# A change to a kernel

A Trainium2 kernel in Tile for eight cores. Each change is traced through the code before it is run; then its result is given, and at the end why.

## The inputs

From the reference program:

~~~python
D_MODEL = 2048
BATCH = 1
SEQ = 256
DEPTH = 1
CTX_LEN = 256
GRID_W = 64
GLA_HEADS = 4
GLA_V_WIDTH = D_MODEL // 2
GLA_K_WIDTH = GLA_V_WIDTH // 2
GLA_HEAD_K = GLA_K_WIDTH // GLA_HEADS
GLA_HEAD_V = GLA_V_WIDTH // GLA_HEADS
GLA_GATE_RANK = 16
GLA_GATE_TEMP = 16.0
GLA_CHUNK = 64
HY_WIDTH = D_MODEL // 2
HY_EMB_DIM = 33
HY_FILTER_HIDDEN = 64
HY_N_INNER = 2
HY_FAST_DECAY = 0.3
HY_SLOW_DECAY = 1.5
HY_DECAY_TARGET = 1e-2
FFN_HIDDEN = ((8 * D_MODEL // 3 + 255) // 256) * 256
NORM_EPS = 1e-6
IN_SIZES = (GLA_K_WIDTH, GLA_K_WIDTH, GLA_V_WIDTH, GLA_GATE_RANK, GLA_GATE_RANK,
            GLA_V_WIDTH, 3 * HY_WIDTH, 2 * D_MODEL)
IN_WIDTH = sum(IN_SIZES)
IN_OFFSETS = tuple(sum(IN_SIZES[:i + 1]) for i in range(len(IN_SIZES) - 1))
CTX_COL_START = IN_SIZES[0]
CTX_COL_END = sum(IN_SIZES[:5])
kernel_name = "hybrid_gla_hyena_dit_layer"
~~~

The reference program's inputs, by name, type and shape, before any split over the cores:

~~~text
x: bfloat16 [1, 256, 2048]
c: bfloat16 [1, 2048]
ctx: bfloat16 [1, 256, 2048]
c_ctx: bfloat16 [2048]
w_ada: bfloat16 [1, 2048, 12288]
b_ada: bfloat16 [1, 12288]
norm_pre_mix: bfloat16 [1, 2048]
norm_post_mix: bfloat16 [1, 2048]
norm_pre_ffn: bfloat16 [1, 2048]
norm_post_ffn: bfloat16 [1, 2048]
w_in: bfloat16 [1, 2048, 10272]
gla_wg_f: bfloat16 [1, 16, 512]
gla_bg_f: bfloat16 [1, 512]
gla_wg_b: bfloat16 [1, 16, 512]
gla_bg_b: bfloat16 [1, 512]
gla_norm: bfloat16 [1, 256]
hy_short_w: bfloat16 [1, 3, 3072]
hy_short_b: bfloat16 [1, 3072]
hy_emb_w: bfloat16 [1, 33, 64]
hy_emb_b: bfloat16 [1, 64]
hy_mlp_w: bfloat16 [1, 2, 64, 64]
hy_mlp_b: bfloat16 [1, 2, 64]
hy_freq: bfloat16 [1, 3, 64]
hy_out_w: bfloat16 [1, 64, 2048]
hy_skip: bfloat16 [1, 1024]
p_gla: bfloat16 [1, 1024, 2048]
p_hy: bfloat16 [1, 1024, 2048]
w_out: bfloat16 [1, 2048, 2048]
ffn_gate: bfloat16 [1, 2048, 5632]
ffn_up: bfloat16 [1, 2048, 5632]
ffn_down: bfloat16 [1, 5632, 2048]
~~~

## The kernel

This version passes the check below. Parts that the changes do not touch are left out, as marked.

~~~python
import math
import ml_dtypes
import numpy as np
from concourse import bass, mybir
AF = mybir.ActivationFunctionType
OP = mybir.AluOpType
BF = mybir.dt.bfloat16
F32 = mybir.dt.float32
EPS = 1e-6
RING = ("core_a", "core_b", "hbm")
def input_shard_spec():
    return {
        "p_gla": (None, None, RING),
        "p_hy": (None, None, RING),
        "w_out": (None, RING, None),
        "ffn_gate": (None, None, RING),
        "ffn_up": (None, None, RING),
        "ffn_down": (None, RING, None),
    }
CB_ID, CB_ONE, CB_C, CB_S, CB_ST = 0, 128, 256, 768, 1280
CB_MF, CB_MB, CB_3F, CB_3B, CB_LF, CB_LB = 1792, 2048, 2304, 2432, 2560, 2688
CB_N = 2816
# ... lines 23 to 52 left out
def const_f32():
    cf = np.zeros((128, 16), np.float32)
# ... lines 55 to 57 left out
    cf[0, 2] = 0.0
# ... lines 59 to 63 left out
    cf[0, 8] = 1.0 / 512
    return cf
def const_z():
    L = 256
    t = np.linspace(0.0, 1.0, L, dtype=np.float32)[:, None]
    w = (2.0 * math.pi / L) * np.arange(L, dtype=np.float32)[:, None]
    fr = np.linspace(1e-4, 15, 16, dtype=np.float32)[None, :]
    z = np.concatenate([t, np.cos(fr * w), -np.sin(fr * w)], axis=-1)
    return np.ascontiguousarray(z.T.astype(np.float32))
def const_delta():
    return np.abs(np.linspace(math.log(0.3) / 1e-2, math.log(1.5) / 1e-2, 1024, dtype=np.float32)).reshape(1, 1024)
def kernel(tc, ins, outs):
    nc = tc.nc
    V, A, G, T, S = nc.vector, nc.scalar, nc.gpsimd, nc.tensor, nc.sync
    groups = [list(range(8))]
    with (
# ... lines 80 to 84 left out
        tc.sbuf_pool(name="b1", bufs=14) as b1p,
        tc.sbuf_pool(name="sn", bufs=2) as snp,
        tc.psum_pool(name="ps", bufs=8) as ps,
        tc.manual_schedule(engines={mybir.EngineType.Activation}),
    ):
        def P(shape, dt=F32, name="pt"):
            return ps.tile(shape, dt, tag="pt", name=name)
        def W():
            return wp.tile([128, 16, 256], BF, tag="w8", name="w8")
        def Q(name):
            return qp.tile([128, 5632], BF, tag="q", name=name)
        def X(name):
            return xp.tile([128, 2048], BF, tag="x", name=name)
        def B1(shape, dt=BF, name="b1"):
            return b1p.tile(shape, dt, tag="b", name=name)
        def T2(shape, dt=F32, name="t2"):
            return t2p.tile(shape, dt, tag="t", name=name)
        queued = []
        def bulk(out, in_, depth=3):
            i = S.dma_start(out=out, in_=in_)
            if len(queued) >= depth:
                tc.add_manual_dep(i.ins, queued[-depth].ins.name,
                                  mybir.DependencyInfo(mybir.DependencyClass.Sync, mybir.DependencyReason.DATA),
                                  reason="few bulk loads in flight")
            queued.append(i)
        def wload(src):
            t = W()
            for k in (0, 8):
                bulk(t[:, k:k + 8, :], src[:, k:k + 8, :])
            return t
        r0 = sb.tile([128, 8, 8], F32, name="r0")
        r0b = sb.tile([128, 8, 8], F32, name="r0b")
        rx = sb.tile([128, 8, 512], BF, name="rx")
        rc = sb.tile([128, 8, 512], BF, name="rc")
        r1 = sb.tile([128, 8, 512], BF, name="r1")
        def halves(t):
            f = t[:].rearrange("p a b -> p (a b)")
            return [f[:, a * 2048:(a + 1) * 2048].rearrange("p (s n) -> p s n", s=8) for a in range(2)]
        r2, r3, r5 = halves(rc), halves(rx), halves(r1)
        r4 = r2
        with tc.collective(replica_groups=groups, sems=14, shared_outs=[r0[:], r0b[:], rx[:], rc[:], r1[:]]) as cc:
            sems = iter(cc.sems)
            def allgather(dst, src):
                k = next(sems)
                n = cc.remote_dma_broadcast_einops(dst, src, remote_sem=k, repeat="R p f -> S p R f")
                cc.wait_inc(k, n, acquire=[dst])
            def alltoall(dst, src):
                k = next(sems)
                n = cc.remote_dma_broadcast_einops(dst, src, remote_sem=k, rearrange="R p S f -> S p R f")
                cc.wait_inc(k, n, acquire=[dst])
            cst = sb.tile([32, 128], BF, name="cst")
            A.dma_start(out=cst[0:16, :], in_=ins["c"][0].rearrange("(r d) -> r d", d=128))
            A.dma_start(out=cst[16:32, :], in_=ins["c_ctx"][:].rearrange("(r d) -> r d", d=128))
            cbt = nc.inline_tensor(const_bf16(), name="cb_tab")
            cb = sb.tile([128, CB_N], BF, name="cb")
# ... lines 140 to 142 left out
            hyw = sb.tile([64, 64 * 3], BF, name="hyw")
            hyr = sb.tile([8, 64], BF, name="hyr")
            cf = sb.tile([128, 16], F32, name="cf")
            zt = sb.tile([33, 256], F32, name="zt")
# ... lines 147 to 160 left out
            wi = ins["w_in"][0].rearrange("(k p) n -> p k n", p=128)
            def load_ada(j):
                return wload(wa[:, :, bass.ds(spid * 256 + j * 2048, 256)])
            ada = {0: load_ada(0), 1: load_ada(1)}
            rows = lambda ap: ap.rearrange("(r d) -> r d", d=128)
            va = sb.tile([32, 128], BF, name="va")
            vst = sb.tile([128, 128], BF, name="vst")
# ... lines 168 to 170 left out
            wlr = sb.tile([128, 16, 32], BF, name="wlr")
# ... lines 172 to 188 left out
            epst = sb.tile([128, 1], F32, name="epst")
# ... lines 190 to 193 left out
            cT = sb.tile([128, 16, 2], BF, name="cT")
# ... lines 195 to 197 left out
            rs = sb.tile([64, 4], F32, name="rs")
# ... lines 199 to 213 left out
            hywf = sb.tile([64, 192], F32, name="hywf")
# ... lines 215 to 218 left out
            hbf = sb.tile([64, 8], F32, name="hbf")
            V.tensor_copy(hbf[:, 0:6], pb[:, 0:6])
            hprev = zt
            MAGIC = 12582912.0
            def mlp(i, hprev):
# ... lines 224 to 232 left out
                hnext = T2([64, 256]) if i < 2 else sb.tile([64, 256], BF, name="hd2")
# ... lines 234 to 240 left out
            vta = sb.tile([128, 28], F32, name="vta")
            V.tensor_copy(vta[:], pva[:])
            pm = P([128, 8])
            m0 = sb.tile([128, 8], F32, name="m0")
# ... lines 245 to 260 left out
            wg = sb.tile([33, 256], BF, name="wg")
# ... lines 262 to 265 left out
            outw = sb.tile([64, 512], BF, name="outw")
            G.dma_start(out=outw[:].rearrange("p (a n) -> p a n", a=2), in_=ins["hy_out_w"][0].rearrange("k (a n) -> k a n", a=2)[:, :, bass.ds(gh * 256, 256)])
            delta = sb.tile([128, 256], F32, name="delta")
# ... lines 269 to 271 left out
            hmask = sb.tile([128, 1], BF, name="hmask")
# ... lines 273 to 275 left out
            def warm(n):
                pt = P([128, 512])
                for _ in range(n):
                    T.matmul(pt[:], lhsT=ident, rhs=ada[0][:, 0:2, :].rearrange("p a b -> p (a b)"), start=True, stop=True)
# ... lines 280 to 282 left out
            vt = sb.tile([128, 76], F32, name="vt")
# ... lines 284 to 287 left out
            x2 = sb.tile([128, 16, 32], F32, name="x2")
            V.tensor_copy(x2[:], pxm[:])
            r0v = r0[:].rearrange("p s (j k c) -> p j c s k", j=2, k=2)
            amod = sb.tile([128, 2, 16], F32, name="amod")
            smod = sb.tile([128, 2, 16], F32, name="smod")
# ... lines 293 to 299 left out
            fw = [ins[k][0].rearrange("(k p) n -> p k n", p=128) for k in ("ffn_gate", "ffn_up")]
            def load_ffn(g, a):
                t = Q("wgu")[:].rearrange("p (k n) -> p k n", k=16)
                for k in (0, 8):
                    bulk(t[:, k:k + 8, :], fw[a][:, k:k + 8, g * 352:(g + 1) * 352])
                return t
            wgu = [[load_ffn(0, 0), load_ffn(0, 1)], None]
            def modulate(dst, src, c):
                v = src[:].rearrange("p s (k a t) -> p k a s t", k=16, a=2)
                for k in range(16):
                    o = dst[:, k, :].rearrange("p (a s t) -> p a s t", a=2, s=8)
                    if c == 1 and k % 3 == 1:
                        G.tensor_scalar(o, v[:, k], amod[:, c, k:k + 1], smod[:, c, k:k + 1], OP.mult, OP.add)
                    elif k % 3 == 2:
                        A.activation(o, v[:, k], AF.Identity, scale=amod[:, c, k:k + 1], bias=smod[:, c, k:k + 1])
                    else:
                        V.tensor_scalar(o, v[:, k], amod[:, c, k:k + 1], smod[:, c, k:k + 1], OP.mult, OP.add)
# ... lines 317 to 319 left out
            lr_tok = sb.tile([128, 4, 32], BF, name="lr_tok")
            def lr_z(first, h):
                pz = P([128, 64])
                for t in range(2):
                    for k in range(16):
                        T.matmul(pz[:, t * 32:t * 32 + 32], lhsT=h[:, k, t * 128:(t + 1) * 128], rhs=wlr[:, k, :], start=k == 0, stop=k == 15)
                V.tensor_copy(lr_tok[:, first:first + 2, :], pz[:].rearrange("p (t n) -> p t n", t=2))
            def gates_in(first, lrT):
                pl = P([32, 256], BF)
                for t in range(2):
                    T.transpose(pl[:, t * 128:(t + 1) * 128], lr_tok[:, first + t, :], ident)
                V.tensor_copy(lrT[0:32, :], pl[:])
            def gates_out(la, lrT):
                pg = P([128, 512])
                for t in range(2):
                    T.matmul(pg[:, t * 256:(t + 1) * 256], lhsT=lrT[:, t * 128:(t + 1) * 128], rhs=wg[:], start=True, stop=True)
                ab = T2([128, 512])
                A.activation(ab[:], pg[:], AF.Abs)
                A.activation(ab[:], ab[:], AF.Exp, scale=-1.0)
                A.activation(ab[:], ab[:], AF.Ln, bias=1.0)
                V.scalar_tensor_tensor(la[:].rearrange("p a b -> p (a b)"), pg[:], 0.0, ab[:], OP.min, OP.subtract)
            la_x = B1([128, 2, 256])
            la_c = B1([128, 2, 256])
            lrT_x = sb.tile([33, 256], BF, name="lrT_x")
            lrT_c = sb.tile([33, 256], BF, name="lrT_c")
            G.memset(lrT_x[:], 1.0)
            G.memset(lrT_c[:], 1.0)
            def ztile(w, c0, out):
                for k in range(16):
                    T.matmul(out, lhsT=w[:, k, c0:c0 + 128], rhs=hx[:, k, :], start=k == 0, stop=k == 15)
            def conv(dst, src, part, i):
                w = lambda tap: vt[:, 50 + tap * 6 + part * 2 + i:51 + tap * 6 + part * 2 + i]
                A.activation(dst, src, AF.Identity, scale=w(1), bias=vt[:, 68 + 2 * part + i:69 + 2 * part + i])
                d3 = dst.rearrange("p (r t) -> p r t", t=64)
                s3 = src.rearrange("p (r t) -> p r t", t=64)
                V.scalar_tensor_tensor(d3[:, :, 1:64], s3[:, :, 0:63], w(0), d3[:, :, 1:64], OP.mult, OP.add)
                V.scalar_tensor_tensor(d3[:, :, 0:63], s3[:, :, 1:64], w(2), d3[:, :, 0:63], OP.mult, OP.add)
            def sigmoid(dst, src, shape):
                tmp = T2(shape)
                A.activation(tmp[:], src, AF.Exp, scale=-1.0)
                A.activation(tmp[:], tmp[:], AF.Ln, bias=1.0)
                A.activation(dst, tmp[:], AF.Exp, scale=-1.0)
            v_tok = sb.tile([128, 2, 256], BF, name="v_tok")
            v_c = B1([128, 2, 256])
            k_c = sb.tile([128, 2, 128], BF, name="k_c")
            def v_z(h, dst, t):
                pz = P([128, 256])
                for k in range(16):
                    T.matmul(pz[:], lhsT=h[:, k, t * 128:(t + 1) * 128], rhs=w1[:, k, :], start=k == 0, stop=k == 15)
                A.copy(dst[:, t, :], pz[:])
            def k_z(t):
                pz = P([128, 128])
                for k in range(16):
                    T.matmul(pz[:], lhsT=hc[:, k, t * 128:(t + 1) * 128], rhs=w0[:, k, 128:256], start=k == 0, stop=k == 15)
                A.copy(k_c[:, t, :], pz[:])
            qs = sb.tile([128, 256], BF, name="qs")
            kb = sb.tile([128, 256], BF, name="kb")
            cv21 = X("cv21")[:].bitcast(F32).rearrange("p (a i t) -> p a i t", a=2, i=2)
            lr_z(0, hx)
            modulate(hc, rc, 1)
            v_z(hx, v_tok, 0)
            gates_in(0, lrT_x)
            v_z(hx, v_tok, 1)
            gates_out(la_x, lrT_x)
            lr_z(2, hc)
# ... lines 385 to 398 left out
            eb = [sb.tile([128, 256], BF, name=f"eb{d}") for d in range(2)]
# ... lines 400 to 413 left out
            kst = sb.tile([128, 4, 128], BF, name="kst")
# ... lines 415 to 417 left out
            for d in range(2):
                for lst, a, b, nm in ((qd, qs, eq, "qd"), (kd, kb, ek, "kd"), (qb, qs, eb, "qb")):
                    t = sb.tile([128, 256], BF, name=f"{nm}{d}") if nm == "qb" else B1([128, 256])
# ... lines 421 to 425 left out
            for d in range(2):
                tri = cb[:, (CB_LF, CB_LB)[d]:(CB_LF, CB_LB)[d] + 128]
                far = 0 if d == 0 else 1
                for t in range(2):
                    o = pw[:, d * 2 + t, :]
                    lac = lambda tt: la_c[:, tt, d * 128:(d + 1) * 128]
                    T.matmul(o, lhsT=tri, rhs=lac(t), start=True, stop=t != far)
                    if t == far:
                        T.matmul(o, lhsT=ones, rhs=lac(1 - t), start=False, stop=True)
            ew = B1([128, 4, 128])
            A.activation(ew[:], pw[:], AF.Exp, scale=1.0 / 16)
            ztile(w2, 128, pz2[:, 1, :])
            sT = sb.tile([128, 4, 128], BF, name="sT")
            G.memset(sT[:], 0.0)
# ... lines 440 to 443 left out
            for d in range(2):
                m = cb[:, (CB_MF, CB_MB)[d] + 128:(CB_MF, CB_MB)[d] + 256]
                for t in range(2):
                    V.copy_predicated(sT[:, 2 * d + t, :], m.bitcast(mybir.dt.uint16), psc[:, 2 * d + t, :])
            for i in range(2):
                conv(cv21[:, 1, i, :], pz2[:, i, :], 1, i)
            u = B1([128, 2, 256])
            G.tensor_tensor(u[:], cv21[:, 0], cv21[:, 1], OP.mult)
            k_z(0)
            k_z(1)
            kw = B1([128, 4, 128])
            for d in range(2):
                V.tensor_tensor(kw[:, 2 * d:2 * d + 2, :], k_c[:], ew[:, 2 * d:2 * d + 2, :], OP.mult)
            dec = T2([128, 2, 256])
            for i in range(2):
                A.activation(dec[:, i, :], delta[:], AF.Exp, scale=cf[:, i:i + 1])
            hs = B1([128, 2, 256])
            hd = B1([128, 2, 256])
            for i in range(2):
                ph = P([128, 512])
                T.matmul(ph[:], lhsT=hprev[:, i * 128:(i + 1) * 128], rhs=outw[:], start=True, stop=True)
                hfs = T2([128, 256])
                V.tensor_tensor(hfs[:], ph[:, 0:256], dec[:, i, :], OP.mult)
                hbs = T2([128, 256])
                V.scalar_tensor_tensor(hbs[:], ph[:, 256:512], cf[:, 2 + i:3 + i], dec[:, i, :], OP.mult, OP.mult)
                G.tensor_tensor(hs[:, i, :], hbs[:], hfs[:], OP.add)
                G.tensor_tensor(hd[:, i, :], hbs[:], hfs[:], OP.subtract)
            v_z(hc, v_c, 0)
            v_z(hc, v_c, 1)
            ps0 = P([128, 2, 256])
            for d in range(2):
                for t in range(2):
                    T.matmul(ps0[:, d, :], lhsT=kw[:, 2 * d + t, :], rhs=v_c[:, t, :], start=t == 0, stop=t == 1)
            state = [[None] * 4, [None] * 4]
            order = [[0, 1, 2, 3], [3, 2, 1, 0]]
            for d in range(2):
                t = sb.tile([128, 256], BF, name=f"st{d}0")
                V.tensor_copy(t[:], ps0[:, d, :])
                state[d][order[d][0]] = t
            for n in range(3):
                for d in range(2):
                    c, nx = order[d][n], order[d][n + 1]
                    r = (c % 2) * 64
                    pkv = P([128, 256])
                    T.matmul(pkv[:], lhsT=kst[r:r + 64, 2 * d + c // 2, :], rhs=v_tok[r:r + 64, c // 2, :], start=True, stop=True)
                    last = c * 64 + (63 if d == 0 else 0)
                    t = sb.tile([128, 256], BF, name=f"st{d}{n + 1}")
                    V.scalar_tensor_tensor(t[:], state[d][c][:], eb[d][:, last:last + 1], pkv[:], OP.mult, OP.add)
                    state[d][nx] = t
            pu = P([128, 2, 256], BF)
            for t in range(2):
                for i in range(2):
                    T.transpose(pu[:, t, i * 128:(i + 1) * 128], u[:, i, t * 128:(t + 1) * 128], ident)
            uT = B1([128, 2, 256])
            V.tensor_copy(uT[:], pu[:])
            sg = T2([128, 2, 256])
            sigmoid(sg[:], pz2[:], [128, 2, 256])
            for dv in range(2):
                V.scalar_tensor_tensor(sg[:, dv, :], pz2[:, dv, :], vt[:, 48 + dv:49 + dv], sg[:, dv, :], OP.mult, OP.mult)
            ur = B1([128, 2, 256])
            vi = B1([128, 2, 256])
            for dst, tab in ((ur, Ct), (vi, Sp)):
                pf = P([128, 2, 256])
                for f in range(2):
                    for i in range(2):
                        T.matmul(pf[:, f, :], lhsT=tab[:, i, f * 128:(f + 1) * 128], rhs=uT[:, i, :], start=i == 0, stop=i == 1)
                A.copy(dst[:], pf[:])
            po = P([128, 2, 256])
            for dv in range(2):
                for t in range(2):
                    o = po[:, dv, t * 128:(t + 1) * 128]
                    vv = v_tok[:, t, dv * 128:(dv + 1) * 128]
                    T.matmul(o, lhsT=vv, rhs=sT[:, t, :], start=True, stop=False)
                    T.matmul(o, lhsT=vv, rhs=sT[:, 2 + t, :], start=False, stop=False)
                    for c in (2 * t, 2 * t + 1):
                        for d in range(2):
                            T.matmul(po[:, dv, c * 64:(c + 1) * 64], lhsT=state[d][c][:, dv * 128:(dv + 1) * 128], rhs=qb[d][:, c * 64:(c + 1) * 64],
                                     start=False, stop=(c == 2 * t + 1 and d == 1))
            fa = sb.tile([128, 2, 256], BF, name="fa")
            fb = sb.tile([128, 2, 256], BF, name="fb")
            fc = sb.tile([128, 2, 256], BF, name="fc")
            for f in range(2):
                pf = P([128, 2, 256])
                for i in range(2):
                    T.matmul(pf[:, 0, :], lhsT=Ct[:, i, f * 128:(f + 1) * 128], rhs=hs[:, i, :], start=i == 0, stop=i == 1)
                for i in range(2):
                    T.matmul(pf[:, 1, :], lhsT=Sp[:, i, f * 128:(f + 1) * 128], rhs=hd[:, i, :], start=i == 0, stop=i == 1)
                A.mul(fa[:, f, :], pf[:, 0, :], cf[:, 4 + f:5 + f])
                V.tensor_scalar(fc[:, f, :], pf[:, 0, :], cf[:, 6 + f:7 + f], None, OP.mult)
                A.mul(fb[:, f, :], pf[:, 1, :], cf[:, 6 + f:7 + f])
            pf = P([128, 256])
            for i in range(2):
                T.matmul(pf[:], lhsT=Sp[:, i, 0:128], rhs=hs[:, i, :], start=i == 0, stop=i == 1)
            V.scalar_tensor_tensor(fc[:, 0, :], pf[:], cf[:, 8:9], fc[:, 0, :], OP.mult, OP.add)
            y4 = X("y4")[:].rearrange("p (a f t) -> p a f t", a=4, f=2)
            V.tensor_tensor(y4[:, 0], ur[:], fa[:], OP.mult)
            V.tensor_tensor(y4[:, 1], vi[:], fb[:], OP.mult)
            V.tensor_tensor(y4[:, 0], y4[:, 0], y4[:, 1], OP.add)
            V.tensor_tensor(y4[:, 2], vi[:], fc[:], OP.mult)
            V.tensor_tensor(y4[:, 3], ur[:], fb[:], OP.mult)
            V.tensor_tensor(y4[:, 2], y4[:, 2], y4[:, 3], OP.subtract)
            osq = B1([128, 2, 256])
            A.activation(osq[:], po[:], AF.Square)
            V.tensor_tensor(sg[:], sg[:], po[:], OP.mult)
            cv0 = X("cv0")[:, 0:1024].bitcast(F32).rearrange("p (i t) -> p i t", i=2)
            px = P([128, 2, 256], BF)
            for i in range(2):
                for t in range(2):
                    T.transpose(px[:, i, t * 128:(t + 1) * 128], v_tok[:, t, i * 128:(i + 1) * 128], ident)
            for i in range(2):
                conv(cv0[:, i, :], px[:, i, :], 0, i)
            py = P([128, 2, 256])
            for i in range(2):
                for n, (src, tab) in enumerate(((0, Ct), (2, St))):
                    for f in range(2):
                        T.matmul(py[:, i, :], lhsT=y4[:, src, f, i * 128:(i + 1) * 128], rhs=tab[:, f, :], start=n == 0 and f == 0, stop=n == 1 and f == 1)
            pn = P([128, 256])
            for dv in range(2):
                T.matmul(pn[:], lhsT=ones, rhs=osq[:, dv, :], start=dv == 0, stop=dv == 1)
            rn = B1([128, 256], F32)
            A.activation(rn[:], pn[:], AF.Ln, scale=1.0 / 256, bias=epst[:])
            A.activation(rn[:], rn[:], AF.Exp, scale=-0.5)
            yh = B1([128, 2, 256])
            for i in range(2):
                V.scalar_tensor_tensor(cv21[:, 0, i, :], u[:, i, :], vt[:, 74 + i:75 + i], py[:, i, :], OP.mult, OP.add)
            V.tensor_tensor(yh[:], cv21[:, 0], cv0, OP.mult)
            s1 = sb.tile([128, 2, 256], BF, name="s1")
            V.tensor_tensor(s1[:], sg[:], rn[:].unsqueeze(1).broadcast_to([128, 2, 256]), OP.mult)
            V.copy_predicated(s1[:].rearrange("p a b -> p (a b)"), hmask[:].bitcast(mybir.dt.uint16).broadcast_to([128, 512]), yh[:].rearrange("p a b -> p (a b)"))
            allgather(r1[:], s1[:].rearrange("p a b -> p (a b)"))
            for j in range(3, 5):
                ada[j] = load_ada(j)
            wo = W()
            wov = wo[:].rearrange("p a b -> p (a b)").rearrange("p (k n) -> p k n", k=2)
            wos = ins["w_out"][0].rearrange("(k p) n -> p k n", p=128)
            for k in range(2):
                bulk(wov[:, k, :], wos[:, k, :])
            wgu[1] = [load_ffn(1, 0), load_ffn(1, 1)]
            kn = (128, 128, 96, 128, 128, 96)
            ko = (0, 128, 256, 352, 480, 608)
            wd = []
# ... lines 585 to 587 left out
                    n = kn[k + i]
                    bulk(t[0:n, i, :], ins["ffn_down"][0, ko[k + i]:ko[k + i] + n, :])
                wd.append(t)
            ada[5] = load_ada(5)
            m1 = sb.tile([128, 8], F32, name="m1")
            md = sb.tile([128, 4, 16], F32, name="md")
            mdv = lambda a: md[:, a, :].rearrange("p (s k) -> p s k", k=2)
            vv2 = lambda a: vt[:, a:a + 16].rearrange("p (s k) -> p s k", k=2)
            rbv = r0b[:].rearrange("p s (j k) -> p j s k", j=4)
            def mod2(js):
                pm2 = P([128, 8])
                lo, hi = (js[0] - 2) * 2, (js[-1] - 1) * 2
                for j in js:
                    for h in range(2):
                        c0 = (j - 2) * 2 + h
                        for k in range(16):
                            T.matmul(pm2[:, c0:c0 + 1], lhsT=ada[j][:, k, h * 128:(h + 1) * 128], rhs=cT[:, k, 0:1], start=k == 0, stop=k == 15)
                V.tensor_tensor(m1[:, lo:hi], pm2[:, lo:hi], vta[:, 20 + lo:20 + hi], OP.add)
                allgather(r0b[:, :, lo:hi], m1[:, lo:hi])
            r1v = r1[:].rearrange("p s (a t) -> p s a t", a=2)
            def merge(a):
                tk = slice(a * 128, (a + 1) * 128)
                gate = []
                for i in range(2):
                    pg = P([128, 2, 128])
                    for q in range(2):
                        for k in range(16):
                            T.matmul(pg[:, q, :], lhsT=wm[i][:, k, q * 128:(q + 1) * 128], rhs=hx[:, k, tk], start=k == 0, stop=k == 15)
                    t = sb.tile([128, 2, 128], BF, name=f"gate{a}{i}")
                    sigmoid(t[:], pg[:], [128, 2, 128])
                    gate.append(t)
                return gate
            def project(a, gate):
                tk = slice(a * 128, (a + 1) * 128)
                for i in (1, 0):
                    pa = P([128, 2, 128])
                    for q in range(2):
                        for k in range(8):
                            T.matmul(pa[:, q, :], lhsT=wpj[:, 8 * i + k, q * 128:(q + 1) * 128], rhs=r1v[:, 4 * i + k // 2, k % 2, tk], start=k == 0, stop=k == 7)
                    V.tensor_tensor(gate[i][:], gate[i][:], pa[:], OP.mult)
                mg = B1([128, 2, 128])
                V.tensor_tensor(mg[:], gate[0][:], gate[1][:], OP.add)
                return mg
            def reduce_out(rhs, lhs, nk, dst, between=None):
                snd = snp.tile([128, 8, 16, 16], BF, tag="snd", name="snd")
                for c in range(0, 16, 4):
                    pt = P([128, 4, 128])
                    for i in range(4):
                        for k in range(nk):
                            T.matmul(pt[:, i, :], lhsT=lhs(k, c + i), rhs=rhs(k), start=k == 0, stop=k == nk - 1)
                    o = snd[:, :, c:c + 4, :].rearrange("p s c t -> p c s t")
                    i_ = pt[:].rearrange("p c (s t) -> p c s t", s=8)
                    if c == 4 and between:
                        between()
                    if c % 8 == 0:
                        V.tensor_copy(o, i_)
                    else:
                        A.copy(o, i_)
                alltoall(dst, snd[:].rearrange("p s c t -> p s (c t)"))
            def reduce_in(r):
                pt = P([128, 256])
                for s in range(8):
                    T.matmul(pt[:], lhsT=ident, rhs=r[:, s, :], start=s == 0, stop=s == 7)
                return pt[:].rearrange("p (c t) -> p c t", c=16)
            def rstd(src):
                sq = B1([128, 16, 16])
                A.activation(sq[:], src, AF.Square)
                pt = P([128, 16])
                for k in range(16):
                    T.matmul(pt[:], lhsT=ones, rhs=sq[:, k, :], start=k == 0, stop=k == 15)
                r = T2([128, 16])
                A.activation(r[:], pt[:], AF.Ln, scale=1.0 / 2048, bias=epst[:])
                A.activation(r[:], r[:], AF.Exp, scale=-0.5)
                return r[:].unsqueeze(1).broadcast_to([128, 16, 16])
            bc = lambda a: md[:, a, :].unsqueeze(2).broadcast_to([128, 16, 16])
            def mid(a):
                xa = x2[:, :, a * 16:(a + 1) * 16]
                py = reduce_in(r2[a])
                yield
                ra = rstd(py)
                t1 = T2([128, 16, 16])
                V.tensor_tensor(t1[:], py, bc(0), OP.mult)
                V.tensor_tensor(t1[:], t1[:], ra, OP.mult)
                V.tensor_tensor(xa, xa, t1[:], OP.add)
                yield
                rb = rstd(xa)
                t2 = T2([128, 16, 16])
                V.tensor_tensor(t2[:], xa, bc(2), OP.mult)
                V.tensor_tensor(t2[:], t2[:], rb, OP.mult)
                h2 = B1([128, 16, 16])
                V.tensor_tensor(h2[:], t2[:], bc(1), OP.add)
                allgather(r3[a], h2[:].rearrange("p c t -> p (c t)"))
            act = [[sb.tile([128, 3, 128], BF, name=f"act{a}{g}") for g in range(2)] for a in range(2)]
            def gate_up(a, g):
                r3v = r3[a].rearrange("p s (c t) -> p c s t", c=16)
                for m in range(3):
                    n = 128 if m < 2 else 96
                    pt = P([128, 2, 128])
                    for i in range(2):
                        for k in range(16):
                            T.matmul(pt[0:n, i, :], lhsT=wgu[g][i][:, k, m * 128:m * 128 + n], rhs=r3v[:, k], start=k == 0, stop=k == 15)
                    sil = T2([128, 128])
                    A.activation(sil[0:n, :], pt[0:n, 0, :], AF.Silu)
                    V.tensor_tensor(act[a][g][0:n, m, :], sil[0:n, :], pt[0:n, 1, :], OP.mult)
            def down(a):
                reduce_out(lambda k: act[a][k // 3][0:kn[k], k % 3, :], lambda k, c: wd[k // 2][0:kn[k], k % 2, c * 128:(c + 1) * 128], 6, r4[a])
            def last(a):
                xa = x2[:, :, a * 16:(a + 1) * 16]
                py = reduce_in(r4[a])
                ra = rstd(py)
                t1 = T2([128, 16, 16])
                V.tensor_tensor(t1[:], py, bc(3), OP.mult)
                V.tensor_tensor(t1[:], t1[:], ra, OP.mult)
                ob = B1([128, 2, 128])
                V.tensor_tensor(ob[:].rearrange("p g (t c) -> p c g t", c=8), xa.rearrange("p (c g) t -> p c g t", g=2),
                                t1[:].rearrange("p (c g) t -> p c g t", g=2), OP.add)
                po = P([128, 2, 128], BF)
                for g in range(2):
                    T.transpose(po[:, g, :], ob[:, g, :], ident)
                so = B1([128, 2, 128])
                V.tensor_copy(so[:], po[:])
                allgather(r5[a], so[:].rearrange("p g d -> p (g d)"))
            def store(a):
                ov = outs[0][0, a * 128:(a + 1) * 128, :].rearrange("(s t) (c n) -> (t c) s n", s=8, c=8)
                (S, A)[a].dma_start(out=ov, in_=r5[a])
            gate_a = merge(0)
            mod2((2, 3, 4))
            V.tensor_tensor(mdv(0), rbv[:, 0], vv2(0), OP.mult)
            V.tensor_copy(mdv(1), rbv[:, 1])
            V.scalar_tensor_tensor(mdv(2), rbv[:, 2], 1.0, vv2(16), OP.add, OP.mult)
            outp = lambda a, gate: (lambda m: reduce_out(lambda k: m[:, k, :], lambda k, c: wov[:, k, c * 128:(c + 1) * 128], 2, r2[a]))(project(a, gate))
            outp(0, gate_a)
            gate_b = merge(1)
            m0 = mid(0)
            next(m0)
            mgb = project(1, gate_b)
            next(m0)
            reduce_out(lambda k: mgb[:, k, :], lambda k, c: wov[:, k, c * 128:(c + 1) * 128], 2, r2[1], lambda: next(m0, None))
            for _ in mid(1):
                pass
            A.preload_act_table_set("silu_and_others")
            for a in range(2):
                for g in range(2):
                    gate_up(a, g)
            mod2((5,))
            V.tensor_tensor(mdv(3), rbv[:, 3], vv2(32), OP.mult)
            A.preload_act_table_set("natural_log_exp_and_others")
            down(0)
            down(1)
            last(0)
# ... lines 738 to 741 left out
~~~

## The check

Each version is built for the chip and then run in the instruction-level simulator with its race detector on. The run must end, and the outputs must be finite and agree with the reference within bounds. A version can fail by a data race, a semaphore race, a deadlock, NaN or inf, wrong values, a read of memory that it has not written, or a refusal by the build. The simulator fills memory that was never written with NaN and refuses most reads of bytes that still belong to an earlier tile. Tile gives a tile its slot at its first write; tiles of one tag take their slots in the order in which the code first writes them, while other ready work may be reordered; a deadlock over slots is found when the kernel is built.

## Change 1, to the kernel above

~~~diff
--- before.py
+++ after.py
@@ -85,7 +85,7 @@
         tc.sbuf_pool(name="b1", bufs=14) as b1p,
         tc.sbuf_pool(name="sn", bufs=2) as snp,
         tc.psum_pool(name="ps", bufs=8) as ps,
-        tc.manual_schedule(engines={mybir.EngineType.Activation}),
+        tc.manual_schedule(engines={mybir.EngineType.Activation, mybir.EngineType.Pool}),
     ):
         def P(shape, dt=F32, name="pt"):
             return ps.tile(shape, dt, tag="pt", name=name)
@@ -355,10 +355,12 @@
                 V.scalar_tensor_tensor(d3[:, :, 1:64], s3[:, :, 0:63], w(0), d3[:, :, 1:64], OP.mult, OP.add)
                 V.scalar_tensor_tensor(d3[:, :, 0:63], s3[:, :, 1:64], w(2), d3[:, :, 0:63], OP.mult, OP.add)
             def sigmoid(dst, src, shape):
-                tmp = T2(shape)
-                A.activation(tmp[:], src, AF.Exp, scale=-1.0)
-                A.activation(tmp[:], tmp[:], AF.Ln, bias=1.0)
-                A.activation(dst, tmp[:], AF.Exp, scale=-1.0)
+                tmp = T2([128] + shape[1:])[0:shape[0]]
+                A.activation(tmp, src, AF.Abs)
+                A.activation(tmp, tmp, AF.Exp, scale=-1.0)
+                A.activation(tmp, tmp, AF.Ln, bias=1.0)
+                V.scalar_tensor_tensor(tmp, src, 0.0, tmp, OP.min, OP.subtract)
+                A.activation(dst, tmp, AF.Exp)
             v_tok = sb.tile([128, 2, 256], BF, name="v_tok")
             v_c = B1([128, 2, 256])
             k_c = sb.tile([128, 2, 128], BF, name="k_c")
@@ -449,11 +451,6 @@
                 conv(cv21[:, 1, i, :], pz2[:, i, :], 1, i)
             u = B1([128, 2, 256])
             G.tensor_tensor(u[:], cv21[:, 0], cv21[:, 1], OP.mult)
-            k_z(0)
-            k_z(1)
-            kw = B1([128, 4, 128])
-            for d in range(2):
-                V.tensor_tensor(kw[:, 2 * d:2 * d + 2, :], k_c[:], ew[:, 2 * d:2 * d + 2, :], OP.mult)
             dec = T2([128, 2, 256])
             for i in range(2):
                 A.activation(dec[:, i, :], delta[:], AF.Exp, scale=cf[:, i:i + 1])
@@ -468,8 +465,66 @@
                 V.scalar_tensor_tensor(hbs[:], ph[:, 256:512], cf[:, 2 + i:3 + i], dec[:, i, :], OP.mult, OP.mult)
                 G.tensor_tensor(hs[:, i, :], hbs[:], hfs[:], OP.add)
                 G.tensor_tensor(hd[:, i, :], hbs[:], hfs[:], OP.subtract)
+            k_z(0)
+            pu = P([128, 2, 256], BF)
+            for t in range(2):
+                for i in range(2):
+                    T.transpose(pu[:, t, i * 128:(i + 1) * 128], u[:, i, t * 128:(t + 1) * 128], ident)
+            uT = B1([128, 2, 256])
+            V.tensor_copy(uT[:], pu[:])
+            k_z(1)
+            sg = T2([128, 2, 256])
+            sigmoid(sg[:], pz2[:], [128, 2, 256])
+            for dv in range(2):
+                V.scalar_tensor_tensor(sg[:, dv, :], pz2[:, dv, :], vt[:, 48 + dv:49 + dv], sg[:, dv, :], OP.mult, OP.mult)
+            ur = B1([128, 2, 256])
+            vi = B1([128, 2, 256])
+            for dst, tab in ((ur, Ct), (vi, Sp)):
+                pf = P([128, 2, 256])
+                for f in range(2):
+                    for i in range(2):
+                        T.matmul(pf[:, f, :], lhsT=tab[:, i, f * 128:(f + 1) * 128], rhs=uT[:, i, :], start=i == 0, stop=i == 1)
+                A.copy(dst[:], pf[:])
+            cv0 = X("cv0")[:, 0:1024].bitcast(F32).rearrange("p (i t) -> p i t", i=2)
+            px = P([128, 2, 256], BF)
+            for i in range(2):
+                for t in range(2):
+                    T.transpose(px[:, i, t * 128:(t + 1) * 128], v_tok[:, t, i * 128:(i + 1) * 128], ident)
+            fa = sb.tile([128, 2, 256], BF, name="fa")
+            fb = sb.tile([128, 2, 256], BF, name="fb")
+            fc = sb.tile([128, 2, 256], BF, name="fc")
+            for f in range(2):
+                pf = P([128, 2, 256])
+                for i in range(2):
+                    T.matmul(pf[:, 0, :], lhsT=Ct[:, i, f * 128:(f + 1) * 128], rhs=hs[:, i, :], start=i == 0, stop=i == 1)
+                for i in range(2):
+                    T.matmul(pf[:, 1, :], lhsT=Sp[:, i, f * 128:(f + 1) * 128], rhs=hd[:, i, :], start=i == 0, stop=i == 1)
+                A.mul(fa[:, f, :], pf[:, 0, :], cf[:, 4 + f:5 + f])
+                V.tensor_scalar(fc[:, f, :], pf[:, 0, :], cf[:, 6 + f:7 + f], None, OP.mult)
+                A.mul(fb[:, f, :], pf[:, 1, :], cf[:, 6 + f:7 + f])
+            pf = P([128, 256])
+            for i in range(2):
+                T.matmul(pf[:], lhsT=Sp[:, i, 0:128], rhs=hs[:, i, :], start=i == 0, stop=i == 1)
+            V.scalar_tensor_tensor(fc[:, 0, :], pf[:], cf[:, 8:9], fc[:, 0, :], OP.mult, OP.add)
+            for i in range(2):
+                conv(cv0[:, i, :], px[:, i, :], 0, i)
+            kw = B1([128, 4, 128])
+            for d in range(2):
+                V.tensor_tensor(kw[:, 2 * d:2 * d + 2, :], k_c[:], ew[:, 2 * d:2 * d + 2, :], OP.mult)
             v_z(hc, v_c, 0)
+            y4 = X("y4")[:].rearrange("p (a f t) -> p a f t", a=4, f=2)
+            V.tensor_tensor(y4[:, 0], ur[:], fa[:], OP.mult)
+            V.tensor_tensor(y4[:, 1], vi[:], fb[:], OP.mult)
+            V.tensor_tensor(y4[:, 0], y4[:, 0], y4[:, 1], OP.add)
+            V.tensor_tensor(y4[:, 2], vi[:], fc[:], OP.mult)
+            V.tensor_tensor(y4[:, 3], ur[:], fb[:], OP.mult)
+            V.tensor_tensor(y4[:, 2], y4[:, 2], y4[:, 3], OP.subtract)
             v_z(hc, v_c, 1)
+            py = P([128, 2, 256])
+            for i in range(2):
+                for n, (src, tab) in enumerate(((0, Ct), (2, St))):
+                    for f in range(2):
+                        T.matmul(py[:, i, :], lhsT=y4[:, src, f, i * 128:(i + 1) * 128], rhs=tab[:, f, :], start=n == 0 and f == 0, stop=n == 1 and f == 1)
             ps0 = P([128, 2, 256])
             for d in range(2):
                 for t in range(2):
@@ -490,24 +545,10 @@
                     t = sb.tile([128, 256], BF, name=f"st{d}{n + 1}")
                     V.scalar_tensor_tensor(t[:], state[d][c][:], eb[d][:, last:last + 1], pkv[:], OP.mult, OP.add)
                     state[d][nx] = t
-            pu = P([128, 2, 256], BF)
-            for t in range(2):
-                for i in range(2):
-                    T.transpose(pu[:, t, i * 128:(i + 1) * 128], u[:, i, t * 128:(t + 1) * 128], ident)
-            uT = B1([128, 2, 256])
-            V.tensor_copy(uT[:], pu[:])
-            sg = T2([128, 2, 256])
-            sigmoid(sg[:], pz2[:], [128, 2, 256])
-            for dv in range(2):
-                V.scalar_tensor_tensor(sg[:, dv, :], pz2[:, dv, :], vt[:, 48 + dv:49 + dv], sg[:, dv, :], OP.mult, OP.mult)
-            ur = B1([128, 2, 256])
-            vi = B1([128, 2, 256])
-            for dst, tab in ((ur, Ct), (vi, Sp)):
-                pf = P([128, 2, 256])
-                for f in range(2):
-                    for i in range(2):
-                        T.matmul(pf[:, f, :], lhsT=tab[:, i, f * 128:(f + 1) * 128], rhs=uT[:, i, :], start=i == 0, stop=i == 1)
-                A.copy(dst[:], pf[:])
+            yh = B1([128, 2, 256])
+            for i in range(2):
+                V.scalar_tensor_tensor(cv21[:, 0, i, :], u[:, i, :], vt[:, 74 + i:75 + i], py[:, i, :], OP.mult, OP.add)
+            V.tensor_tensor(yh[:], cv21[:, 0], cv0, OP.mult)
             po = P([128, 2, 256])
             for dv in range(2):
                 for t in range(2):
@@ -519,54 +560,15 @@
                         for d in range(2):
                             T.matmul(po[:, dv, c * 64:(c + 1) * 64], lhsT=state[d][c][:, dv * 128:(dv + 1) * 128], rhs=qb[d][:, c * 64:(c + 1) * 64],
                                      start=False, stop=(c == 2 * t + 1 and d == 1))
-            fa = sb.tile([128, 2, 256], BF, name="fa")
-            fb = sb.tile([128, 2, 256], BF, name="fb")
-            fc = sb.tile([128, 2, 256], BF, name="fc")
-            for f in range(2):
-                pf = P([128, 2, 256])
-                for i in range(2):
-                    T.matmul(pf[:, 0, :], lhsT=Ct[:, i, f * 128:(f + 1) * 128], rhs=hs[:, i, :], start=i == 0, stop=i == 1)
-                for i in range(2):
-                    T.matmul(pf[:, 1, :], lhsT=Sp[:, i, f * 128:(f + 1) * 128], rhs=hd[:, i, :], start=i == 0, stop=i == 1)
-                A.mul(fa[:, f, :], pf[:, 0, :], cf[:, 4 + f:5 + f])
-                V.tensor_scalar(fc[:, f, :], pf[:, 0, :], cf[:, 6 + f:7 + f], None, OP.mult)
-                A.mul(fb[:, f, :], pf[:, 1, :], cf[:, 6 + f:7 + f])
-            pf = P([128, 256])
-            for i in range(2):
-                T.matmul(pf[:], lhsT=Sp[:, i, 0:128], rhs=hs[:, i, :], start=i == 0, stop=i == 1)
-            V.scalar_tensor_tensor(fc[:, 0, :], pf[:], cf[:, 8:9], fc[:, 0, :], OP.mult, OP.add)
-            y4 = X("y4")[:].rearrange("p (a f t) -> p a f t", a=4, f=2)
-            V.tensor_tensor(y4[:, 0], ur[:], fa[:], OP.mult)
-            V.tensor_tensor(y4[:, 1], vi[:], fb[:], OP.mult)
-            V.tensor_tensor(y4[:, 0], y4[:, 0], y4[:, 1], OP.add)
-            V.tensor_tensor(y4[:, 2], vi[:], fc[:], OP.mult)
-            V.tensor_tensor(y4[:, 3], ur[:], fb[:], OP.mult)
-            V.tensor_tensor(y4[:, 2], y4[:, 2], y4[:, 3], OP.subtract)
             osq = B1([128, 2, 256])
             A.activation(osq[:], po[:], AF.Square)
             V.tensor_tensor(sg[:], sg[:], po[:], OP.mult)
-            cv0 = X("cv0")[:, 0:1024].bitcast(F32).rearrange("p (i t) -> p i t", i=2)
-            px = P([128, 2, 256], BF)
-            for i in range(2):
-                for t in range(2):
-                    T.transpose(px[:, i, t * 128:(t + 1) * 128], v_tok[:, t, i * 128:(i + 1) * 128], ident)
-            for i in range(2):
-                conv(cv0[:, i, :], px[:, i, :], 0, i)
-            py = P([128, 2, 256])
-            for i in range(2):
-                for n, (src, tab) in enumerate(((0, Ct), (2, St))):
-                    for f in range(2):
-                        T.matmul(py[:, i, :], lhsT=y4[:, src, f, i * 128:(i + 1) * 128], rhs=tab[:, f, :], start=n == 0 and f == 0, stop=n == 1 and f == 1)
             pn = P([128, 256])
             for dv in range(2):
                 T.matmul(pn[:], lhsT=ones, rhs=osq[:, dv, :], start=dv == 0, stop=dv == 1)
             rn = B1([128, 256], F32)
             A.activation(rn[:], pn[:], AF.Ln, scale=1.0 / 256, bias=epst[:])
             A.activation(rn[:], rn[:], AF.Exp, scale=-0.5)
-            yh = B1([128, 2, 256])
-            for i in range(2):
-                V.scalar_tensor_tensor(cv21[:, 0, i, :], u[:, i, :], vt[:, 74 + i:75 + i], py[:, i, :], OP.mult, OP.add)
-            V.tensor_tensor(yh[:], cv21[:, 0], cv0, OP.mult)
             s1 = sb.tile([128, 2, 256], BF, name="s1")
             V.tensor_tensor(s1[:], sg[:], rn[:].unsqueeze(1).broadcast_to([128, 2, 256]), OP.mult)
             V.copy_predicated(s1[:].rearrange("p a b -> p (a b)"), hmask[:].bitcast(mybir.dt.uint16).broadcast_to([128, 512]), yh[:].rearrange("p a b -> p (a b)"))
@@ -578,7 +580,9 @@
             wos = ins["w_out"][0].rearrange("(k p) n -> p k n", p=128)
             for k in range(2):
                 bulk(wov[:, k, :], wos[:, k, :])
-            wgu[1] = [load_ffn(1, 0), load_ffn(1, 1)]
+            g1 = load_ffn(1, 0)
+            ada[5] = load_ada(5)
+            wgu[1] = [g1, load_ffn(1, 1)]
             kn = (128, 128, 96, 128, 128, 96)
             ko = (0, 128, 256, 352, 480, 608)
             wd = []
@@ -588,7 +592,6 @@
                     n = kn[k + i]
                     bulk(t[0:n, i, :], ins["ffn_down"][0, ko[k + i]:ko[k + i] + n, :])
                 wd.append(t)
-            ada[5] = load_ada(5)
             m1 = sb.tile([128, 8], F32, name="m1")
             md = sb.tile([128, 4, 16], F32, name="md")
             mdv = lambda a: md[:, a, :].rearrange("p (s k) -> p s k", k=2)
@@ -625,9 +628,11 @@
                         for k in range(8):
                             T.matmul(pa[:, q, :], lhsT=wpj[:, 8 * i + k, q * 128:(q + 1) * 128], rhs=r1v[:, 4 * i + k // 2, k % 2, tk], start=k == 0, stop=k == 7)
                     V.tensor_tensor(gate[i][:], gate[i][:], pa[:], OP.mult)
+                    if i == 1:
+                        yield None
                 mg = B1([128, 2, 128])
                 V.tensor_tensor(mg[:], gate[0][:], gate[1][:], OP.add)
-                return mg
+                yield mg
             def reduce_out(rhs, lhs, nk, dst, between=None):
                 snd = snp.tile([128, 8, 16, 16], BF, tag="snd", name="snd")
                 for c in range(0, 16, 4):
@@ -678,17 +683,18 @@
                 V.tensor_tensor(h2[:], t2[:], bc(1), OP.add)
                 allgather(r3[a], h2[:].rearrange("p c t -> p (c t)"))
             act = [[sb.tile([128, 3, 128], BF, name=f"act{a}{g}") for g in range(2)] for a in range(2)]
-            def gate_up(a, g):
+            def gate_up(a, gm):
+                g, m = gm // 3, gm % 3
                 r3v = r3[a].rearrange("p s (c t) -> p c s t", c=16)
-                for m in range(3):
-                    n = 128 if m < 2 else 96
-                    pt = P([128, 2, 128])
-                    for i in range(2):
-                        for k in range(16):
-                            T.matmul(pt[0:n, i, :], lhsT=wgu[g][i][:, k, m * 128:m * 128 + n], rhs=r3v[:, k], start=k == 0, stop=k == 15)
-                    sil = T2([128, 128])
-                    A.activation(sil[0:n, :], pt[0:n, 0, :], AF.Silu)
-                    V.tensor_tensor(act[a][g][0:n, m, :], sil[0:n, :], pt[0:n, 1, :], OP.mult)
+                n = 128 if m < 2 else 96
+                pt = P([128, 2, 128])
+                for i in range(2):
+                    for k in range(16):
+                        T.matmul(pt[0:n, i, :], lhsT=wgu[g][i][:, k, m * 128:m * 128 + n], rhs=r3v[:, k], start=k == 0, stop=k == 15)
+                sil = T2([128, 128])
+                sigmoid(sil[0:n, :], pt[0:n, 0, :], [n, 128])
+                V.tensor_tensor(sil[0:n, :], sil[0:n, :], pt[0:n, 0, :], OP.mult)
+                V.tensor_tensor(act[a][g][0:n, m, :], sil[0:n, :], pt[0:n, 1, :], OP.mult)
             def down(a):
                 reduce_out(lambda k: act[a][k // 3][0:kn[k], k % 3, :], lambda k, c: wd[k // 2][0:kn[k], k % 2, c * 128:(c + 1) * 128], 6, r4[a])
             def last(a):
@@ -710,28 +716,31 @@
             def store(a):
                 ov = outs[0][0, a * 128:(a + 1) * 128, :].rearrange("(s t) (c n) -> (t c) s n", s=8, c=8)
                 (S, A)[a].dma_start(out=ov, in_=r5[a])
+            mod2((2, 3, 4))
             gate_a = merge(0)
-            mod2((2, 3, 4))
             V.tensor_tensor(mdv(0), rbv[:, 0], vv2(0), OP.mult)
             V.tensor_copy(mdv(1), rbv[:, 1])
             V.scalar_tensor_tensor(mdv(2), rbv[:, 2], 1.0, vv2(16), OP.add, OP.mult)
-            outp = lambda a, gate: (lambda m: reduce_out(lambda k: m[:, k, :], lambda k, c: wov[:, k, c * 128:(c + 1) * 128], 2, r2[a]))(project(a, gate))
-            outp(0, gate_a)
+            def out_proj(a, m, between=None):
+                reduce_out(lambda k: m[:, k, :], lambda k, c: wov[:, k, c * 128:(c + 1) * 128], 2, r2[a], between)
+            for mg in project(0, gate_a):
+                pass
+            out_proj(0, mg)
             gate_b = merge(1)
             m0 = mid(0)
             next(m0)
-            mgb = project(1, gate_b)
+            pr = project(1, gate_b)
+            next(pr)
             next(m0)
-            reduce_out(lambda k: mgb[:, k, :], lambda k, c: wov[:, k, c * 128:(c + 1) * 128], 2, r2[1], lambda: next(m0, None))
-            for _ in mid(1):
-                pass
-            A.preload_act_table_set("silu_and_others")
-            for a in range(2):
-                for g in range(2):
-                    gate_up(a, g)
+            mg = next(pr)
+            out_proj(1, mg, lambda: next(m0, None))
             mod2((5,))
             V.tensor_tensor(mdv(3), rbv[:, 3], vv2(32), OP.mult)
-            A.preload_act_table_set("natural_log_exp_and_others")
+            m1_ = mid(1)
+            for n in range(12):
+                gate_up(n // 6, n % 6)
+                if n in (1, 2, 3):
+                    next(m1_, None)
             down(0)
             down(1)
             last(0)
~~~

### Trace

1. Hunks, in order.
 - `manual_schedule` gains Pool.
 - `sigmoid` becomes Abs, Exp, Ln, a Vector min/subtract, Exp, with `tmp` cut from a 128-partition `t` tile.
 - `k_z`, `kw`, `pu`/`uT`, `sg`, `ur`/`vi`, `cv0`/`px`, `fa`/`fb`/`fc`, `y4`, `py` and `yh` are reordered (tags `b`, `x`, `t`, `pt`).
 - `ada[5]` loads between the two second-half FFN loads (tags `w8`, `q`).
 - `project` becomes a generator.
 - `gate_up(a, gm)` does one m-tile and builds SiLU from `sigmoid`.
 - The tail calls `mod2((2,3,4))` before `merge(0)` and `mod2((5,))` before `mid(1)`, spreads `mid(1)` over `gate_up`, and drops both table preloads.

2. Pool in program order. Visible Pool work includes `modulate(hc, rc, 1)` for k%3==1, the memsets of `lrT_x`, `lrT_c` and `sT`, then `u`, `hs`, `hd`, and DMA starts such as `outw`. Can an earlier Pool instruction need a later one? `u` needs `cv21[:,0]` and `cv21[:,1]`, both written by `conv` calls above it. `hs` needs `hbs` and `hfs`, written just above. Each operand is produced earlier in the code, so only slot waits could close a cycle. Semaphores between dependent Pool instructions remain Tile's work, so the Trainium skill's warning that consecutive Pool instructions are no barrier between Q7 cores is met.

3. Tag `b`, 14 slots. First writes from `ew` on: `ew`, `u`, `hs`, `hd`, `uT`, `ur`, `vi`, `kw`, `v_c`, `yh`, `osq`, `rn`. If nothing were released up to `yh`, that is 10 tiles. `hs` and `hd` die at the `pf` matmuls, `ur` and `vi` at `y4`, `ew` at `kw`, `kw` and `v_c` at `ps0`. At `rn` the live ones are `u` (possibly), `yh`, `osq`, `rn`. Earlier tiles such as `la_c` and the `qd`/`kd` ones have readers none of which needs a later tile. No cycle. The longer life of `ew` costs one slot.

4. Tag `x`. Old first-write order: `cv21`, `y4`, `cv0`. New: `cv21`, `cv0`, `y4`. `yh` releases both `cv21` and `cv0`; it needs `py`, which needs `y4`. With two slots, `y4` would wait for a release that needs `y4`. With three it is free. The old order could have run with two, since `y4` dies at `py` without `cv0`. The slot count of `xp` is in the omitted pool lines, so nothing printed establishes this cycle. It stays the main uncertainty.

5. PSUM, 8 slots. `pz2` lives to the `sg` products. After `hd` come `k_z` pz, `pu`, pz, two `pf`, `px`, three `pf`, two v pz, `py`, `ps0`, six `pkv`, `po`, `pn`. Long holders are `pz2`, then `px` until `conv`, then `py` until the `cv21` products, with `ps0` beside it. Does the Activation order trap one? It runs copy `k_c` 0, copy `k_c` 1, sigmoid, copies `ur` and `vi`, muls `fa`/`fb` twice, conv `cv0` twice, copies `v_c`, square. `px` waits behind the `fa` muls, whose `pf` tiles need two further slots at most. They exist.

6. New `sigmoid`. For `sg`, `T2([128,2,256])[0:128]`; for the 96-row m-tile, `T2([128,128])[0:96]` against `pt[0:96, 0, :]`. Value: min(x,0) − ln(1+exp(−|x|)) is log sigmoid, and Exp gives sigmoid. `V.scalar_tensor_tensor(tmp, src, 0.0, tmp, OP.min, OP.subtract)` has one PSUM tensor and one SBUF tensor, within the Trainium skill's limit of one PSUM tensor input for VectorE. In-place access is at identical addresses. All rows read are written by Abs first. Tag `t`: `tmp` is first written before `sg` or `sil`; two live here, whereas `dec`, `hfs`, `hbs` already give three together.

7. `gate_up`. n=0: g=0, m=0, 128 rows. n=5: g=1, m=2, 96 rows. n=6: a=1, m=0. n=11: a=1, g=1, m=2. Every `act[a][g][0:n,m,:]` is written, and `down` reads exactly `kn` rows. `sil*pt[:,0]`, then `*pt[:,1]`, gives SiLU(gate)*up, each product with one PSUM tensor.

8. `mid` generators. `m0`: first `next` makes `py`; the second, after half of `project(1)`, updates `xa`; the third comes from `between` at c==4 and sends `r3[0]`. That precedes `gate_up(0,0)`. `m1_`: nexts at n=1, 2, 3; the third sends `r3[1]`, before n=6 reads it. `py` is the only thing kept across a yield besides `xa`.

9. `project`. It yields None after i=1, then `mg`. The `for mg` loop ends with the tile from the second yield; `next(pr)` twice gives None and then the tile. `out_proj` receives the tile as argument `m`, so later rebinding of `mg` is harmless.

10. Load order. `bulk` makes each load wait for the third before it. Could `ada[5]` hold up what frees its `w8` slot? Earlier `w8` users are read in `mod2((2,3,4))`, `merge`, `project` and `out_proj`, none of which needs `wgu[1]` or `wd`. Its predecessor `load_ffn(1,0)` needs a `q` slot: the old order already read `wgu[1]` for a=0 before finishing `wgu[0]` for a=1 with Activation in order, so four such tiles had to fit. `mod2((2,3,4))` ahead of `merge(0)` has no Activation instruction, and TensorE is not manual, so merge can proceed while `ada[4]` loads.

11. Remote buffers. `mod2` sends columns 0:6 and 6:8 of `r0b`, disjoint, and each call takes its own semaphore from `sems`; the number of collectives is unchanged. `r4[0]` reuses `r2[0]`: a peer's `down(0)` needs `r3[0]` from every core, sent after each core's `reduce_in(r2[0])`. `r4[1]` follows `r3[1]` likewise. `r5[0]` overwrites half of `r1`, which `project(1)` reads; `down(0)`'s `A.copy` stands behind the Activation work of `gate_up` for a=1, which needs `r3[1]` from every core and thus their `project(1)`. This one closes.

12. Removed preloads: Silu is gone, and Exp, Ln and Abs were already used together in `gates_out`. The Trainium skill says a compiler pass places loads before activations that need one.

13. Weighing: no certain fault appears. The riskiest new access is `y4`'s first write behind `cv0`, whose slot count is not printed; of those that close, the riskiest is the remote write to `r5[0]`, closed by `gate_up(1, …)` ahead of `down(0)` on Activation. The forecast is a pass, with a slot deadlock as the residual risk.

Verdict before the run: it passes the check (chance of passing: 77 in 100).

### Result

The version passed the check.

## Why change 1 passed

A near version produced NaN or inf:

~~~text
concourse.bass_interp.WorkerFailure: Worker process crashed during simulation: 1 (exit code 1), 2 (exit code 1), 3 (exit code 1), 4 (exit code 1), 5 (exit code 1), 6 (exit code 1), 7 (exit code 1), 8 (exit code 1)
Worker 1 raised bass_rust.NonfiniteError: dt.float32@pt_1535_set:[[256, 128], [1, 128]]_acted has 1 nonfinite elements, 0.006103515625%
(The other workers' errors are in this exception's `raised`, and on stderr.)
~~~

From that version to this one:

~~~diff
--- before.py
+++ after.py
@@ -356,8 +356,10 @@
                 V.scalar_tensor_tensor(d3[:, :, 0:63], s3[:, :, 1:64], w(2), d3[:, :, 0:63], OP.mult, OP.add)
             def sigmoid(dst, src, shape):
-                tmp = T2(shape)
-                A.activation(tmp[:], src, AF.Exp, scale=-1.0)
-                A.activation(tmp[:], tmp[:], AF.Ln, bias=1.0)
-                A.activation(dst, tmp[:], AF.Exp, scale=-1.0)
+                tmp = T2([128] + shape[1:])[0:shape[0]]
+                A.activation(tmp, src, AF.Abs)
+                A.activation(tmp, tmp, AF.Exp, scale=-1.0)
+                A.activation(tmp, tmp, AF.Ln, bias=1.0)
+                V.scalar_tensor_tensor(tmp, src, 0.0, tmp, OP.min, OP.subtract)
+                A.activation(dst, tmp, AF.Exp)
             v_tok = sb.tile([128, 2, 256], BF, name="v_tok")
             v_c = B1([128, 2, 256])
~~~

The place that needed the new `sigmoid` is the SiLU rebuilt from it in `gate_up`. Its source, `pt[0:n, 0, :]`, is an unnormalised gate projection and may be strongly negative.

The old first step was `A.activation(tmp[:], src, AF.Exp, scale=-1.0)`. For a source below about −88, exp of the negated value exceeds the fp32 range, although the true sigmoid is simply near 0.

The near version has that form. Its message names a `pt` view `[[256, 128], [1, 128]]`: 128 partitions of a 256-wide tile, 128 columns. That fits `pt[0:128, 0, :]`; `merge` passes all of `pg`. One bad element of 128 × 128 = 16384 is 0.0061035%, as printed. The two versions differ only in `sigmoid`, and of the near version's three activations there only the first Exp reads a `pt` tile; Ln and the last Exp read `tmp`, a tile named `t2`.

This version takes `AF.Abs` first, so the following Exp has an argument of at most 0 and a result of at most 1. Ln then sees 1 to 2, and `OP.min, OP.subtract` yields log sigmoid, at most 0, so the last Exp cannot overflow. The rule that a nonfinite value fails comes from the check and the message; the bound comes from the code. The new order of the Hyena and GLA work ran without a slot deadlock or race.

On a chip. No chip run of this version is shown, and a pass in the simulator leaves that open.

The trace in hindsight. Step 6 decided it: it showed that Abs, Exp, Ln and the subtraction give log sigmoid and that every row read is written. It stopped at equality and did not say that the replaced Exp overflows for strongly negative gates, which is the risk the near run shows.



The slot counts behind step 4 (`xp`) and step 10 (`w8`, `q`) are in left-out lines; step 10 inferred the room for four FFN tiles from the printed old order. The result settles both in the build: no slot cycle exists for `y4` behind `cv0`, or for `ada[5]` between the FFN loads.

To carry over. When SiLU is rebuilt from Exp and Ln, check the range of every intermediate on the source it now receives: an Exp of the negated value can overflow where the final result is near zero, while Exp of −|x| stays at most 1.
